# A change to a kernel

A Trainium2 kernel in raw Bass. Each change is traced through the code before it is run; then its result is given, and at the end why.

## The inputs

From the reference program:

~~~python
D_MODEL = 1024
BATCH = 1
SEQ = 256
DEPTH = 1
DEC_BATCH = 8
DEC_SEQ = 16
PAST_LEN = 256
CHUNK = 64
Q_BLOCK = 128
N_MEM = 256
H_MLA = 8
Q_LORA = 256
KV_LORA = 128
NOPE_DIM = 64
ROPE_DIM = 32
V_DIM = 64
ROPE_THETA = 10000.0
MLA_SCALE = (NOPE_DIM + ROPE_DIM) ** -0.5
H_FOX = 8
HD_FOX = 64
FOX_SCALE = HD_FOX ** -0.5
FORGET_BIAS_INIT = 3.0
H_MEM = 4
HD_MEM = 128
MEM_SCALE = HD_MEM ** -0.5
N_BRANCH = 3
N_EXPERTS = 64
TOP_K = 8
N_GROUPS = 8
TOPK_GROUPS = 4
D_EXPERT = 256
D_SHARED = 256
ROUTED_SCALE = 2.5
ALPHA = (2 * DEPTH) ** 0.25
BETA = (8 * DEPTH) ** -0.25
NORM_EPS = 1e-5
NEG_INF = -1e30
IN_WIDTHS = (Q_LORA, KV_LORA, ROPE_DIM, H_FOX * HD_FOX, H_FOX * HD_FOX, H_FOX * HD_FOX, H_FOX,
             H_MEM * HD_MEM, N_BRANCH * D_MODEL)
D_IN = sum(IN_WIDTHS)
kernel_name = "hybrid_mla_fox_memory_moe_stream_step"
~~~

The reference program's inputs, by name, type and shape:

~~~text
x_prompt: float32 [1, 256, 1024]
x_sample: float32 [8, 16, 1024]
mem_prompt: float32 [1, 256, 1024]
cache_mla_latent: float32 [1, 8, 256, 128]
cache_mla_krope: float32 [1, 8, 256, 32]
cache_fox_k: float32 [1, 8, 256, 8, 64]
cache_fox_v: float32 [1, 8, 256, 8, 64]
cache_fox_logf: float32 [1, 8, 256, 8]
cache_mem_k: float32 [1, 8, 256, 4, 128]
cache_mem_v: float32 [1, 8, 256, 4, 128]
ln1_g: float32 [1, 1024]
ln1_b: float32 [1, 1024]
w_in: float32 [1, 1024, 5544]
b_f: float32 [1, 8]
q_norm_g: float32 [1, 256]
w_q_up: float32 [1, 256, 768]
kv_norm_g: float32 [1, 128]
w_kv_up: float32 [1, 128, 1024]
w_mem_k: float32 [1, 1024, 512]
w_mem_v: float32 [1, 1024, 512]
w_br_mla: float32 [1, 512, 1024]
w_br_fox: float32 [1, 512, 1024]
w_br_mem: float32 [1, 512, 1024]
w_out: float32 [1, 1024, 1024]
ln2_g: float32 [1, 1024]
ln2_b: float32 [1, 1024]
w_router: float32 [1, 1024, 64]
router_bias: float32 [1, 64]
w_e_gate: float32 [1, 64, 1024, 256]
w_e_up: float32 [1, 64, 1024, 256]
w_e_down: float32 [1, 64, 256, 1024]
w_s_gate: float32 [1, 1024, 256]
w_s_up: float32 [1, 1024, 256]
w_s_down: float32 [1, 256, 1024]
~~~

## The kernel

This version passes the check below. Parts that the changes do not touch are left out, as marked.

~~~python
from contextlib import ExitStack
import numpy as np
import concourse.bass as bass
from concourse import mybir
F32 = mybir.dt.float32
I32 = mybir.dt.int32
ALU = mybir.AluOpType
ACT = mybir.ActivationFunctionType
AX = mybir.AxisListType.X
P = 128
D = 1024
KD = D // P
SEQ, NB, NQ, PAST, NMEM = 256, 8, 16, 256, 256
TT = 3
T = TT * P
H, HM = 8, 4
QL, KVL, RD, ND = 256, 128, 32, 64
CHUNK = 64
E, TOPK, NG, TG = 64, 8, 8, 4
FE = 256
CAP = 64
PAIRS = E // 2
MORE = T * TOPK // (CAP + 1) + 1
FIXED = 2
LAST = PAIRS + (MORE + 1) // 2
AHEAD = 3
COLS = 2 * (LAST + AHEAD)
ALPHA = 2.0 ** 0.25
EPS = 1e-5
NEG = -1e30
MLA_SCALE = float(96 ** -0.5)
FOX_SCALE = 0.125
MEM_SCALE = float(128 ** -0.5)
OFF = {}
# ... lines 35 to 38 left out
CST = {}
# ... lines 40 to 45 left out
NCST = _c
def constants():
    c = np.zeros((P, NCST), np.float32)
    def put(name, a):
        o, w = CST[name]
        c[:a.shape[0], o:o + w] = a
# ... lines 52 to 64 left out
    half = RD // 2
# ... lines 66 to 98 left out
    def both(name, col, n):
        w.append((name, 0, col, n))
        w.append((name, 4, col, n))
# ... lines 102 to 116 left out
def plan():
    U = units()
    s = []
    for j in range(TT):
        for half in range(2):
# ... lines 122 to 126 left out
        for half in range(2):
# ... lines 128 to 163 left out
    def gate_piece():
        n, k = pieces.pop(0)
        s.append(("P", "g", n) if k == KD - 2 else ("gpiece", n, k))
# ... lines 167 to 177 left out
                gate_piece()
        if 1 <= n <= n_u:
            s.append(("norm", n - 1))
        if 2 <= n <= n_u + 1:
            s.append(("T", "p", n - 2))
        if 3 <= n <= n_u + 2:
            s.append(("V", "o", n - 3))
        if n >= 4 and U[n - 4][0] == "mla":
            s.append(("V", "ov", n - 4))
    while pieces:
        gate_piece()
    for br in range(3):
        for cb in range(2):
            for j in range(TT):
                s.append(("V", "b", br, cb, j))
    for j in range(TT):
        for half in range(2):
            s.append(("T", "y", j, half))
    for j in range(TT):
# ... lines 197 to 216 left out
        for half in range(2):
            s.append(("V", "shd", j, half))
    return s
def build(nc, a, outs):
    U = units()
    PLAN = plan()
    WU = w_units()
    NW = 4
    pos_in = {}
    count = {"P": 0, "S": 0, "T": 0, "V": 0}
    for st in PLAN:
        if st[0] in count:
            pos_in[st] = count[st[0]]
            count[st[0]] += 1
    def done_at(*st):
        return pos_in[st] + 1
# ... lines 233 to 246 left out
    PROJ_STORES = 12
    first_of = {"lat": 0, "fk": 2, "fv": 4, "fq": 6, "mq": 8, "mk": 10, "mv": 12, "g": 14, "br": 26, "out": 32, "s_gate": 36, "s_up": 37, "s_down": 38}
    with ExitStack() as ctx:
        def region(name, cols):
            return ctx.enter_context(nc.sbuf_tensor(name, [P, cols], F32))
        def sem(name):
            return ctx.enter_context(nc.semaphore(name))
        class Space:
            def __init__(self, reg, cols, at=0):
                self.reg, self.cols, self.at = reg, cols, at
            def take(self, *shape):
                n = int(np.prod(shape))
                v = self.reg[:, self.at:self.at + n]
                self.at += n
                assert self.at <= self.cols, (self.at, self.cols)
                if len(shape) == 2:
                    v = v.rearrange("p (a b) -> p a b", b=shape[1])
                if len(shape) == 3:
                    v = v.rearrange("p (a b c) -> p a b c", b=shape[1], c=shape[2])
                return v
# ... lines 267 to 271 left out
        R_O = region("branch_out", o_cols)
        R_Y = region("merge", y_cols)
        R_W = region("weight_ring", w_cols)
        R_A = region("arena", a_cols)
        R_M = region("small", m_cols)
        idx = ctx.enter_context(nc.sbuf_tensor("idx", [P, 8], I32))
        table = ctx.enter_context(nc.sbuf_tensor("table", [1, 64], I32))
        def cc(name, rows=P):
            o, w = CST[name]
            return cst[0:rows, o:o + w]
# ... lines 282 to 284 left out
        oT = R_O[:, :].rearrange("p (r k t) -> p r k t", r=3, k=4)
        A = Space(R_A, a_cols)
# ... lines 287 to 305 left out
        OE = Space(R_O, o_cols)
        mem_sb = OE.take(2, D)
        memT = OE.take(KD, 256)
        YE = Space(R_Y, y_cols)
# ... lines 310 to 315 left out
        B = Space(R_A, a_cols, late)
# ... lines 317 to 319 left out
        mvc = [B.take(2, 512) for _ in range(2)]
        fkTc = B.take(4, 256)
        mkTc = B.take(4, 256)
        L = Space(lngb, lngb_cols)
# ... lines 324 to 329 left out
        Y = Space(R_Y, y_cols)
# ... lines 331 to 333 left out
        olat = [Y.take(P) for _ in range(2)]
        M = Space(R_M, m_cols)
# ... lines 336 to 345 left out
        FR = M.take(T)
        FX = M.take(256)
        LH = [M.take(256), Y.take(256)]
        qbd_mem = M.take(4, 32)
        mx = M.take(len(U))
        sm = M.take(len(U))
        rs = M.take(len(U))
# ... lines 353 to 357 left out
        G = Space(R_M, m_cols, mark_fr)
# ... lines 359 to 361 left out
        N = Space(R_Y, y_cols)
# ... lines 363 to 367 left out
        TGP = R_W[:, 6144:6144 + TT * COLS * 3].rearrange("p (j x) -> p j x", j=TT)
        tgp = TGP.rearrange("p j (e c) -> p j e c", c=3)
        t8 = N.take(TT, TOPK)
        wsum = N.take(TT)
        counts, chunks, first, more_n = (N.take(1) for _ in range(4))
        over = N.take(5)
        offs = N.take(48)
        since, is_in, begun, shift = (N.take(48) for _ in range(4))
        pcol = [N.take(TT, 6) for _ in range(2)]
        info = N.take(4, 2)
        empty = N.take(1)
        XO = Space(R_O, o_cols)
        onehot = [XO.take(TT, 2, CAP) for _ in range(2)]
        after_onehot = XO.at
        xgT = [XO.take(KD, P) for _ in range(2)]
        sil = XO.take(256)
        hid = XO.take(256)
        hidT = XO.take(2, P)
        xg = [R_M[:, mark_fr:mark_fr + D], lngb[:, 0:D]]
        yo = [R_W[:, i * D:(i + 1) * D] for i in range(2)]
        zeros = lngb[:, 0:D]
        SH = Space(R_O, o_cols, after_onehot)
# ... lines 390 to 397 left out
        gates_dram = nc.dram_tensor("gates", (6 * TT, P, 512), F32, kind="Internal").ap()
        x1_dram = nc.dram_tensor("x1_rows", (T, D), F32, kind="Internal").ap()
        sum_dram = nc.dram_tensor("sum", (2 * T, D), F32, kind="Internal").ap()
        sum_rows = sum_dram[0:T].rearrange("(j p) d -> p j d", p=P)
        more_rows = sum_dram[T:2 * T].rearrange("(j p) d -> p j d", p=P)
        ps = {r: [ctx.enter_context(nc.psum_tensor(f"ps_{r}{i}", [P, 512], F32)) for i in range(2)] for r in "PSTV"}
        done = {r: sem(f"{r}_done") for r in "PSTV"}
        free = {r: sem(f"{r}_free") for r in "PSTV"}
# ... lines 406 to 428 left out
        norm_ready = sem("norm_ready")
# ... lines 430 to 452 left out
        dst_ready = sem("dst_ready")
# ... lines 454 to 466 left out
        down_free = sem("down_free")
        rows_stored = sem("rows_stored")
        rows_free = sem("rows_free")
# ... lines 470 to 484 left out
        }
        def rowblocks(m, k0, nk, c0, n):
            return m[k0 * P:(k0 + nk) * P, c0:c0 + n].rearrange("(k p) n -> p k n", p=P)
        def unit_stage(n):
            return U[n][4], U[n][5] // P
        def if_more(eng):
            eng.wait_ge(flag_ready, 1)
            n = eng.value_load(table[0:1, 48:49], min_val=0, max_val=MORE)
            return eng.If(n > 2 * FIXED)
        HEAD = (PAIRS + FIXED) // 2
# ... lines 495 to 511 left out
        def _(sp):
# ... lines 513 to 526 left out
            def load_more(n):
                load_pair(n, n % 2, [sp.value_load(table[0:1, i:i + 1], min_val=0, max_val=E - 1)
                                     for i in (2 * (n - PAIRS), 2 * (n - PAIRS) + 1)])
# ... lines 530 to 546 left out
            for n in range(14, 14 + NW):
                w_load(sp, n)
            def wait_unit(kind, b, ring):
                n = next(i for i, u in enumerate(U) if u[:3] == (kind, "s", b))
                sp.wait_ge(done[ring], done_at("V", "o", n))
# ... lines 552 to 557 left out
            for b in range(NB):
                if b >= 2:
                    wait_unit("mla", b - 2, "V")
                sp.dma_start(latc[b % 2], a["cache_mla_latent"][0, b].rearrange("(t p) c -> p t c", p=P)).then_inc(vcache["lat"][b % 2], 16)
                sp.dma_start(krc[b % 2], a["cache_mla_krope"][0, b].rearrange("(t p) c -> p t c", p=P)).then_inc(vcache["lat"][b % 2], 16)
# ... lines 563 to 571 left out
                if b >= 2:
                    wait_unit("mem", b - 2, "V")
                sp.dma_start(mvc[b % 2], a["cache_mem_v"][0, b].rearrange("(t p) h c -> p t (h c)", p=P)).then_inc(vcache["mv"][b % 2], 16)
            for n in range(first_of["br"], len(WU)):
                w_load(sp, n)
# ... lines 577 to 608 left out
        def store_pair(eng, name, src):
            eng.dma_start(flat_out("p_" + name, 2), src[:, 0:2, :]).then_inc(stored, 16)
            eng.dma_start(flat_out("s_" + name, 1), src[:, 2:3, :]).then_inc(stored, 16)
        def flat_out(name, nj):
            o = outs[name]
            nd = len(o.shape)
            if nd == 4:
                return o.rearrange("o b s c -> (o b s) c").rearrange("(j p) c -> p j c", p=P)
            return o.rearrange("o b s h c -> (o b s) (h c)").rearrange("(j p) c -> p j c", p=P)
        @block.gpsimd
        def _(pool):
# ... lines 620 to 642 left out
            def gather(n, q):
                pool.wait_ge(idx_ready, n + 1)
                if not isinstance(n, int) or n >= 2:
                    pool.wait_ge(xg_turned, 2 * n - 2)
                pool.sem_inc(gathers_started, 1)
                pool.indirect_dma_start(xg[q], None, x1_dram, bass.IndirectOffsetOnAxis(ap=idx[:, q:q + 1], axis=0),
                                        bounds_check=T - 1, oob_is_err=False).then_inc(xg_loaded[q], 16)
            def scatter(n, q):
                pool.wait_ge(down_free, 2 * n + 4)
                pool.wait_ge(dst_ready, n + 1)
                pool.sem_inc(scatters_started, 1)
                pool.indirect_dma_start(sum_dram, bass.IndirectOffsetOnAxis(ap=idx[:, 2 + q:3 + q], axis=0), yo[q], None,
                                        bounds_check=2 * T - 1, oob_is_err=False, compute_op=ALU.add).then_inc(rows_stored, 16)
                pool.wait_ge(rows_stored, 16 * (n + 1))
                pool.sem_inc(rows_free, 1)
            def pairs(lo, hi):
                with pool.Fori(lo, hi) as i:
                    for q in range(2):
                        gather(i * 2 + q + 2, q)
                        scatter(i * 2 + q, q)
# ... lines 663 to 675 left out
        def _(pe):
            mm = nc.tensor.matmul
            def bank(st):
                n = pos_in[st]
                if n >= 2:
                    pe.wait_ge(free[st[0]], n - 1)
                return ps[st[0]][n % 2]
            def w_wait(n):
                s = n % NW
                per = [32 if WU[m][0] == "lat" else 16 for m in range(n + 1) if m % NW == s]
                pe.wait_ge(w_loaded[s], sum(per))
                return wring[:, s]
            def tr(out, in_, n):
                return nc.tensor.transpose(out, in_, ident[0:n, 0:n])
            def tok_major(st, first, src, j, w):
                out = bank(st)
                for k in range(KD):
                    if k % 4 == 0:
                        slot = w_wait(first + k // 4)
                    last = mm(out[:, 0:w], src[:, k, j * P:(j + 1) * P], slot[:, k % 4, 0:w], start=(k == 0), stop=(k == KD - 1))
                last.then_inc(done["P"], 1)
            def feat_major(st, first, m):
                out = bank(st)
                for k in range(KD):
                    if k % 4 == 0:
                        slot = w_wait(first + k // 4)
                    last = mm(out[:, 0:T], slot[:, k % 4, m * P:(m + 1) * P], xT[:, k, :], start=(k == 0), stop=(k == KD - 1))
                last.then_inc(done["P"], 1)
# ... lines 704 to 739 left out
            def values(n):
# ... lines 741 to 750 left out
                            v = latc[i % 2][:, t, :] if t < 2 else latn[:, 2, :]
                        last = mm(out[:, 0:P], v, pt[:, t * P:(t + 1) * P], start=(t == 0), stop=(t == nk - 1))
                elif kind == "fox" and g == "p":
                    h0 = (i % 2) * 64
                    for t in range(nk):
                        last = mm(out[h0:h0 + 64, 0:P], fv_tok[:, t, i * 64:(i + 1) * 64], pt[:, t * P:(t + 1) * P],
                                  start=(t == 0), stop=(t == nk - 1))
                elif kind == "fox":
                    pe.wait_ge(vcache["fv"][i % 2], 16 * (i // 2 + 1))
                    for m in range(4):
                        for t in range(nk):
                            v = fvc[i % 2][:, t, m * P:(m + 1) * P] if t < 2 else fv_tok[:, 2, m * P:(m + 1) * P]
                            last = mm(out[:, m * 32:(m + 1) * 32], v, pt[:, t * P + m * 32:t * P + (m + 1) * 32],
                                      start=(t == 0), stop=(t == nk - 1))
                elif g == "p":
                    for t in range(nk):
                        last = mm(out[:, 0:P], mv_tok[:, t, i * P:(i + 1) * P], pt[:, t * P:(t + 1) * P],
                                  start=(t == 0), stop=(t == nk - 1))
                else:
                    pe.wait_ge(vcache["mv"][i % 2], 16 * (i // 2 + 1))
                    for m in range(HM):
                        for t in range(nk):
                            last = mm(out[:, m * NQ:(m + 1) * NQ], mvc[i % 2][:, t, m * P:(m + 1) * P],
                                      pt[:, t * P + m * 32:t * P + m * 32 + NQ], start=(t == 0), stop=(t == nk - 1))
                last.then_inc(done["V"], 1)
            def gate_products(n, k0):
                st = ("P", "g", n)
                out = bank(st) if k0 == 0 else ps["P"][pos_in[st] % 2]
                slot = w_wait(first_of["g"] + (n // TT) * 2 + k0 // 4)
                j = n % TT
                for k in (k0, k0 + 1):
                    last = mm(out[:, :], xT[:, k, j * P:(j + 1) * P], slot[:, k % 4, :], start=(k == 0), stop=(k == KD - 1))
                if k0 == KD - 2:
                    last.then_inc(done["P"], 1)
            def slot_tokens(n, par):
                pe.wait_ge(onehot_built, n + 1)
                for j in range(TT):
                    last = mm(ps["S"][0][:, 0:6], onehot[par][:, j].rearrange("p h c -> p (h c)"), pcol[par][:, j, :],
                              start=(j == 0), stop=(j == TT - 1))
                last.then_inc(slots_done, 1)
            def more_chunks():
                pe.wait_ge(mask_ready, 1)
                for j in range(TT):
                    last = mm(ps["S"][1][0:E, 0:1], mask[:, j, :], cc("ones")[:, 0:1], start=(j == 0), stop=(j == TT - 1))
                last.then_inc(slots_done, 1)
                pe.wait_ge(chunks_ready, 1)
                mm(ps["S"][1][0:E, 0:1], cc("strict")[0:E, 0:E], chunks[0:E, :], start=True, stop=True).then_inc(slots_done, 1)
                pe.wait_ge(begun_ready, 1)
                mm(ps["S"][1][:, 0:48], cc("ones")[0:E, 0:P], shift[0:E, :], start=True, stop=True)
                mm(ps["S"][0][0:1, 0:48], cc("tok")[0:E, 0:1], is_in[0:E, :], start=True, stop=True)
                mm(ps["S"][0][0:1, 48:49], cc("ones")[0:E, 0:1], chunks[0:E, :], start=True, stop=True).then_inc(slots_done, 1)
            pe.wait_ge(cst_loaded, 16)
            for st in PLAN:
                ring, key = st[0], st[1:]
                if ring == "T":
# ... lines 806 to 864 left out
                        for m in range(4):
                            last = tr(out[:, m * P:(m + 1) * P], src[:, t, m * P:(m + 1) * P], P)
                    elif key[0] == "p":
                        n = key[1]
                        rows, nk = unit_stage(n)
                        pe.wait_ge(norm_ready, n + 1)
                        out = bank(st)
                        for t in range(nk):
                            last = tr(out[:, t * P:t * P + rows], prob[n % 3][0:rows, t * P:(t + 1) * P], rows)
                    elif key[0] == "y":
                        _, j, half = key
                        pe.wait_ge(free["V"], done_at("V", "b", 2, 1, 2))
                        out = bank(st)
                        for k in range(4):
                            kk = half * 4 + k
                            last = tr(out[:, k * P:(k + 1) * P], y[:, j, kk * P:(kk + 1) * P], P)
                    elif key[0] == "x1":
                        _, j, half = key
                        pe.wait_ge(x1_ready, j + 1)
# ... lines 884 to 888 left out
                elif ring == "P":
# ... lines 890 to 894 left out
                    elif key[0] in ("mk", "mv"):
                        pe.wait_ge(free["T"], done_at("T", "mem", 1, 1))
                        tok_major(st, first_of[key[0]], memT, key[1], 512)
                    elif key[0] in ("fq", "mq"):
# ... lines 899 to 941 left out
                elif ring == "V":
# ... lines 943 to 965 left out
                            last = mm(out[h0:h0 + 64, 0:P], w_kv[:, i * P + 64:(i + 1) * P], olat[key[1] % 2], start=True, stop=True)
                        else:
                            for h in range(H):
                                h0 = (h % 2) * 64
                                last = mm(out[h0:h0 + 64, (h // 2) * NQ:(h // 2 + 1) * NQ], w_kv[:, h * P + 64:(h + 1) * P],
                                          olat[key[1] % 2][:, h * NQ:(h + 1) * NQ], start=True, stop=True)
                        last.then_inc(done["V"], 1)
                    elif key[0] == "b":
                        _, br, cb, j = key
                        pe.wait_ge(free["V"], done_at("V", "o", len(U) - 1))
                        slot = w_wait(first_of["br"] + br * 2 + cb)
                        out = bank(st)
                        for k in range(4):
                            last = mm(out[:, :], oT[:, br, k, j * P:(j + 1) * P], slot[:, k, :], start=(k == 0), stop=(k == 3))
                        last.then_inc(done["V"], 1)
                    elif key[0] == "out":
                        _, j, half = key
                        pe.wait_ge(free["T"], done_at("T", "y", j, 1))
                        out = bank(st)
# ... lines 985 to 997 left out
                    elif key[0] == "pos":
# ... lines 999 to 1001 left out
                        for jj in range(j):
                            mm(out[:, 0:E], cc("ones")[:, 0:P], mask[:, jj, :], start=(jj == 0), stop=False)
                        mm(out[:, 0:E], cc("strict"), mask[:, j, :], start=(j == 0), stop=True).then_inc(done["V"], 1)
                    elif key[0] == "shd":
                        _, j, half = key
# ... lines 1007 to 1013 left out
            def turn(n, q, count):
                pe.wait_ge(xg_loaded[q], 16 * count)
                if not isinstance(n, int):
                    pe.wait_ge(xgT_ready, 2 * n)
                xv = xg[q].rearrange("c (d k) -> c k d", k=KD)
                for half in range(2):
                    for k in range(4):
                        last = nc.tensor.transpose(ps["T"][half][:, k * P:(k + 1) * P], xv[:, half * 4 + k, :], ident)
                    last.then_inc(xg_turned, 1)
            def pair(i, q):
                n = i * 2 + q
                pe.wait_ge(xgT_ready, 2 * n + 2)
                pe.wait_ge(gate_loaded[q], 32 * (i + 1))
                for k in range(KD):
                    for h in range(2):
                        last = mm(ps["P"][0][h * CAP:(h + 1) * CAP, 0:256], xgT[q][:, k, h * CAP:(h + 1) * CAP], ew_gate[2 * q + h][:, k, :],
                                  start=(k == 0), stop=(k == KD - 1))
                last.then_inc(gate_done, 1)
                pe.wait_ge(up_loaded2[q], 32 * (i + 1))
                for k in range(KD):
                    for h in range(2):
                        last = mm(ps["P"][1][h * CAP:(h + 1) * CAP, 0:256], xgT[q][:, k, h * CAP:(h + 1) * CAP], ew_up[2 * q + h][:, k, :],
                                  start=(k == 0), stop=(k == KD - 1))
                last.then_inc(up_done, 1)
                turn(n + 1, 1 - q, i + 1 + q)
                pe.wait_ge(hid_ready, n + 1)
                for m in range(2):
                    last = nc.tensor.transpose(ps["S"][1][:, m * P:(m + 1) * P], hid.rearrange("c (f m) -> c m f", m=2)[:, m, :], ident)
                last.then_inc(hid_turned, 1)
                slot_tokens(n + 2, q)
                pe.wait_ge(down_loaded[q], 32 * (i + 1))
                pe.wait_ge(hidT_ready, n + 1)
                pe.wait_ge(down_free, 2 * n + 2)
                for half in range(2):
                    for m in range(2):
                        for h in range(2):
                            last = mm(ps["V"][half][h * CAP:(h + 1) * CAP, :], hidT[:, m, h * CAP:(h + 1) * CAP],
                                      ew_down[2 * q + h][:, m, half * 512:(half + 1) * 512], start=(m == 0), stop=(m == 1))
                    last.then_inc(down_done, 1)
# ... lines 1053 to 1063 left out
        def _(act):
            chain = [0]
            def link(ins):
                chain[0] += 1
                ins.then_inc(act_step, 1)
                act.wait_ge(act_step, chain[0])
            gates = {"made": 0, "stored": 0}
            def store_gates():
                n = gates["stored"]
                if n < gates["made"]:
                    act.wait_ge(gate_ready, n + 1)
                    act.dma_start(gates_dram[n], estage).then_inc(gates_stored, 16)
                    gates["stored"] += 1
# ... lines 1077 to 1080 left out
            for st in PLAN:
# ... lines 1082 to 1130 left out
                elif ring == "V" and key[0] == "b":
                    n = (key[1] * 2 + key[2]) * TT + key[3]
                    if n == 0:
                        store_gates()
                        act.wait_ge(gates_stored, 16 * 6 * TT)
                        act.wait_ge(free["V"], done_at("V", "o", len(U) - 1))
                        for m in range(2):
                            act.dma_start(egate[m], gates_dram[m]).then_inc(gates_loaded[m], 16)
# ... lines 1139 to 1141 left out
                elif ring == "rms":
                    act.wait_ge(sq_ready, 1)
                    link(fn(rst[:, 0:3], ssq[:, 0:3], ACT.Ln, bias=eps, scale=1.0 / QL))
                    link(fn(rst[:, 3:6], ssq[:, 3:6], ACT.Ln, bias=eps, scale=1.0 / KVL))
                    fn(rst[:, :], rst[:, :], ACT.Exp, scale=-0.5).then_inc(rstd_ready, 1)
                    act.wait_ge(nz_ready, 1)
                    link(fn(lft[:, 2, :], lft[:, 1, :], ACT.Exp))
                    fn(lft[:, 3, :], lft[:, 2, :], ACT.Ln, bias=one).then_inc(lse_ready, 1)
                elif ring == "S":
                    n = key[0]
# ... lines 1152 to 1155 left out
                    fn(prob[n % 3][0:rows, 0:nk * P], ps["S"][n % 2][0:rows, 0:nk * P], ACT.Exp, bias=mx[0:rows, n:n + 1],
                       accum_out=sm[0:rows, n:n + 1]).then_inc(exp_ready, 1)
                    store_gates()
                elif ring == "ln1stats":
                    j = key[0]
                    act.wait_ge(lnv_ready, j + 1)
                    link(fn(rst[:, j:j + 1], rt[:, 0, 2 * j + 1:2 * j + 2], ACT.Ln, bias=eps))
                    fn(rst[:, j:j + 1], rst[:, j:j + 1], ACT.Exp, scale=-0.5).then_inc(rstd1_ready, 1)
                elif st == ("V", "shd", TT - 1, 1):
                    act.wait_ge(free["V"], done_at(*st))
                    act.dma_start(sum_rows, x_sb).then_inc(sum_begun, 16)
                elif st == ("V", "router", 2):
                    act.wait_ge(z_ready, 1)
                    fn(sel, sc, ACT.Exp, scale=-1.0).then_inc(ez_ready, 1)
            def pair(n, q):
                act.wait_ge(gate_done, n + 1)
                fn(sil, ps["P"][0][:, 0:256], ACT.Silu).then_inc(silu_ready, 1)
                act.wait_ge(rows_free, n + 1)
                for half in range(2):
                    act.wait_ge(down_done, 2 * n + half + 1)
                    fn(yo[q][:, half * 512:(half + 1) * 512], ps["V"][half][:, :], ACT.Copy, scale=info[:, q, 1:2])\
                        .then_inc(down_free, 1)
            act.sem_inc(down_free, 2)
            with act.Fori(0, HEAD) as i:
                for q in range(2):
                    pair(i * 2 + q, q)
            with if_more(act):
                with act.Fori(HEAD, LAST // 2) as i:
                    for q in range(2):
                        pair(i * 2 + q, q)
            for j in range(TT):
                act.wait_ge(lnv_ready, TT + j + 1)
                link(fn(rst[:, j:j + 1], rt[:, 0, 2 * j + 1:2 * j + 2], ACT.Ln, bias=eps))
                fn(rst[:, j:j + 1], rst[:, j:j + 1], ACT.Exp, scale=-0.5).then_inc(rstd1_ready, 1)
        @block.vector
        def _(dve):
            V = nc.vector
            steps = {dve_step: 0, more_step: 0}
            now = [dve_step]
            def link(ins):
                steps[now[0]] += 1
                ins.then_inc(now[0], 1)
                dve.wait_ge(now[0], steps[now[0]])
            dve.wait_ge(cst_loaded, 16)
            def rope(out, src, cos, sin, t):
                a1, a2 = src[..., 0:16], src[..., 16:32]
                link(V.tensor_tensor(t[0], a1, cos, ALU.mult))
                link(V.tensor_tensor(t[1], a2, sin, ALU.mult))
                link(V.tensor_tensor(out[..., 0:16], t[0], t[1], ALU.subtract))
                link(V.tensor_tensor(t[0], a1, sin, ALU.mult))
                link(V.tensor_tensor(t[1], a2, cos, ALU.mult))
                link(V.tensor_tensor(out[..., 16:32], t[0], t[1], ALU.add))
            def prep(n):
# ... lines 1209 to 1214 left out
                if kind == "fox" and (g == "s" or q == 0):
                    dve.wait_ge(free["V"], done_at("V", "c", i if g == "s" else "p"))
                if kind == "fox" and g == "p" and q == 0:
                    link(V.tensor_scalar(LH[i % 2], FX, cc("oh")[:, i:i + 1], None, ALU.mult))
# ... lines 1219 to 1237 left out
            def norm_stats(j):
                st6 = rt[:, 1, 16 * j:16 * j + 12]
                link(V.bn_stats(st6[:, 0:6], x_sb[:, j, 0:512]))
                link(V.bn_stats(st6[:, 6:12], x_sb[:, j, 512:D]))
                V.bn_aggr(rt[:, 0, 2 * j:2 * j + 2], st6).then_inc(lnv_ready, 1)
            def norm_apply(j, base, ready):
                dve.wait_ge(rstd1_ready, base + j + 1)
                xv = x_sb[:, j, :]
                link(V.tensor_scalar(xv, xv, rt[:, 0, 2 * j:2 * j + 1], rst[:, j:j + 1], ALU.subtract, ALU.mult))
                link(V.tensor_tensor(xv, xv, lngb[:, 0:D], ALU.mult))
                V.tensor_tensor(xv, xv, lngb[:, D:2 * D], ALU.add).then_inc(ready, 1)
            def route():
                link(V.memset(TGP, 0.0))
# ... lines 1251 to 1267 left out
                link(V.tensor_tensor(rep, rep, cc("before").unsqueeze(1).to_broadcast([P, TT, E]), ALU.mult))
# ... lines 1269 to 1298 left out
            def tables():
                dve.wait_ge(free["V"], done_at("V", "pos", TT - 1))
                link(V.scalar_tensor_tensor(rep, tmp3, 1.0, mask, ALU.add, ALU.mult))
                link(V.memset(tgp[:, :, :, 2], -1.0))
                link(V.tensor_scalar(tgp[:, :, 0:E, 2], rep, -1.0, None, ALU.add))
            def more_chunks():
                dve.wait_ge(slots_done, 1)
                link(V.tensor_copy(counts[0:E], ps["S"][1][0:E, 0:1]))
                link(V.tensor_scalar(over[0:E], cc("chunks", E), counts[0:E], None, ALU.is_lt))
                V.tensor_reduce(chunks[0:E], over[0:E], AX, ALU.add).then_inc(chunks_ready, 1)
                dve.wait_ge(slots_done, 2)
                link(V.tensor_copy(first[0:E], ps["S"][1][0:E, 0:1]))
# ... lines 1311 to 1315 left out
                dve.wait_ge(slots_done, 3)
                V.tensor_copy(table[0:1, 0:49], ps["S"][0][0:1, 0:49]).then_inc(flag_ready, 1)
                link(V.tensor_scalar(offs, ps["S"][1][:, 0:48], 4096.0, None, ALU.add))
            def more_columns(lo, hi):
                dve.wait_ge(flag_ready, 1)
                for i in range(lo, hi):
                    e = dve.value_load(table[0:1, i:i + 1], min_val=0, max_val=E - 1)
                    ins = V.tensor_copy(tgp[:, :, E + i:E + i + 1, :].rearrange("p j o c -> p j (o c)"),
                                        tgp[:, :, bass.ds(e, 1), :].rearrange("p j o c -> p j (o c)"))
                link(ins)
                at = tgp[:, :, E + lo:E + hi, 2]
                link(V.tensor_tensor(at, at, offs[:, lo:hi].unsqueeze(1).to_broadcast([P, TT, hi - lo]), ALU.subtract))
            def build_onehot(n, par):
                V.tensor_copy(pcol[par], tgp[:, :, bass.ds(2 * n, 2), :].rearrange("p j h c -> p j (h c)")).then_inc(column_copied, 1)
                dve.wait_ge(column_copied, n + 1)
                iota = cc("iota").unsqueeze(1).to_broadcast([P, 2, CAP])
                for j in range(TT):
                    pos = pcol[par][:, j, :].rearrange("p (h c) -> p h c", c=3)[:, :, 2:3].to_broadcast([P, 2, CAP])
                    ins = V.tensor_tensor(onehot[par][:, j], iota, pos, ALU.is_equal)
                ins.then_inc(onehot_built, 1)
            def copy_slots(n, par):
                dve.wait_ge(slots_done, n + 4)
                out = ps["S"][0]
                V.tensor_scalar(empty, out[:, 0:1], 0.0, cc("unused"), ALU.is_equal, ALU.mult).then_inc(empty_found, 1)
                V.tensor_copy(info[0:CAP, par, 1:2], out[0:CAP, 1:2])
                V.tensor_copy(info[CAP:P, par, 1:2], out[CAP:P, 4:5])
                dve.wait_ge(empty_found, n + 1)
                V.scalar_tensor_tensor(info[:, par, 0:1], out[:, 0:1], -1.0, empty, ALU.add, ALU.add).then_inc(info_ready, 1)
                dve.wait_ge(info_ready, n + 1)
                V.tensor_copy(idx[:, par:par + 1], info[:, par, 0:1]).then_inc(idx_ready, 1)
            for st in PLAN:
                ring, key = st[0], st[1:]
                if ring == "T":
# ... lines 1349 to 1378 left out
                        V.tensor_copy(latTc.rearrange("p (t c) -> p t c", t=2), src4[:, 0:2, :])
                        last = V.tensor_copy(krTc[0:RD].rearrange("p (t c) -> p t c", t=2), src4[0:RD, 2:4, :])
                    elif key[0] in ("cfk", "cmk"):
                        _, b, t = key
                        kd = "fox" if key[0] == "cfk" else "mem"
                        n = next(i for i, u in enumerate(U) if u[:3] == (kd, "s", b))
                        dve.wait_ge(done["S"], n - 2)
                        dst = fkTc if key[0] == "cfk" else mkTc
                        last = V.tensor_copy(dst[:, :, t * P:(t + 1) * P], src4)
                    elif key[0] == "p":
                        n = key[1]
                        rows, nk = unit_stage(n)
                        if n >= 2:
                            dve.wait_ge(done["V"], done_at("V", "o", n - 2))
                        if rows == P:
                            last = V.tensor_copy(pT[n % 2][:, 0:nk * P], src[:, 0:nk * P])
                        else:
                            last = V.tensor_copy(pT[n % 2].rearrange("p (t r) -> p t r", t=3)[:, 0:nk, 0:rows],
                                                 src4[:, 0:nk, 0:rows])
                    last.then_inc(free["T"], 1)
                elif ring == "P" and key[0] == "g":
                    dve.wait_ge(free["P"], done_at(*st))
                    e = estage
                    link(V.tensor_scalar(e, e, 1.0, None, ALU.add))
                    V.reciprocal(e, e).then_inc(gate_ready, 1)
                elif ring == "rms":
                    dve.wait_ge(free["P"], done_at("P", "lat", 2))
# ... lines 1406 to 1447 left out
                    rows, nk = unit_stage(n)
                    dve.wait_ge(done["S"], n + 1)
                    V.tensor_reduce(mx[0:rows, n:n + 1], ps["S"][n % 2][0:rows, 0:nk * P], AX, ALU.max, negate=True)\
                        .then_inc(max_ready, 1)
                elif ring == "norm":
                    n = key[0]
                    rows, nk = unit_stage(n)
                    dve.wait_ge(exp_ready, n + 1)
                    dve.sem_inc(free["S"], 1)
                    link(V.reciprocal(rs[0:rows, n:n + 1], sm[0:rows, n:n + 1]))
                    pv = prob[n % 3][0:rows, 0:nk * P]
                    V.tensor_scalar(pv, pv, rs[0:rows, n:n + 1], None, ALU.mult).then_inc(norm_ready, 1)
                elif ring == "V":
                    dve.wait_ge(done["V"], done_at(*st))
                    src = ps["V"][pos_in[st] % 2]
                    if key[0] == "c":
                        w = 256 if key[1] == "p" else T
                        if key[1] == "p":
                            link(V.memset(FX, 1.0))
# ... lines 1467 to 1469 left out
                        else:
                            n = next(i for i, u in enumerate(U) if u[:3] == ("fox", "s", key[1]))
                            dve.wait_ge(done["S"], n - 2)
                            q0 = 256 + NQ * key[1]
                            V.tensor_copy(FX[32:40, 0:NQ], src[32:40, q0:q0 + NQ])
                        last = V.tensor_copy(FR[0:32, 0:w], src[0:32, 0:w])
                    elif key[0] == "o":
                        kind, g, i, q, rows, keys = U[key[1]]
                        if kind == "mla":
                            if key[1] >= 2 and U[key[1] - 2][0] == "mla":
                                dve.wait_ge(done["V"], done_at("V", "ov", key[1] - 2))
                            elif g == "s" and i > 0:
                                dve.wait_ge(done["V"], done_at("V", "ov", key[1] - 3))
                            last = V.tensor_copy(olat[key[1] % 2], src[:, 0:P])
                        elif g == "p":
                            br = 1 if kind == "fox" else 2
                            h0, hn, blkk = ((i % 2) * 64, 64, i // 2) if kind == "fox" else (0, P, i)
                            last = V.tensor_copy(oT[h0:h0 + hn, br, blkk, q * P:(q + 1) * P], src[h0:h0 + hn, 0:P])
                        elif kind == "fox":
                            sv = src[:, 0:P].rearrange("p (m c) -> p m c", m=4)
                            ts = slice(256 + NQ * i, 256 + NQ * (i + 1))
                            V.tensor_copy(oT[0:64, 1, :, ts], sv[0:64, :, 0:NQ])
                            last = V.tensor_copy(oT[64:P, 1, :, ts], sv[64:P, :, NQ:2 * NQ])
                        else:
                            ts = slice(256 + NQ * i, 256 + NQ * (i + 1))
                            last = V.tensor_copy(oT[:, 2, :, ts], src[:, 0:64].rearrange("p (m c) -> p m c", m=4))
                    elif key[0] == "ov":
                        kind, g, i, q, rows, keys = U[key[1]]
                        if g == "p":
                            h0 = (i % 2) * 64
                            last = V.tensor_copy(oT[h0:h0 + 64, 0, i // 2, q * P:(q + 1) * P], src[h0:h0 + 64, 0:P])
                        else:
                            ts = slice(256 + NQ * i, 256 + NQ * (i + 1))
                            last = V.tensor_copy(oT[:, 0, :, ts], src[:, 0:64].rearrange("p (m c) -> p m c", m=4))
                    elif key[0] == "b":
# ... lines 1505 to 1556 left out
            def take_turned(n, par):
                for half in range(2):
                    dve.wait_ge(xg_turned, 2 * n + half + 1)
                    V.tensor_copy(xgT[par][:, half * 4:half * 4 + 4, :], ps["T"][half][:, :].rearrange("p (k c) -> p k c", k=4)).then_inc(xgT_ready, 1)
            def pair(n, q):
                dve.wait_ge(silu_ready, n + 1)
                dve.wait_ge(up_done, n + 1)
                V.tensor_tensor(hid, sil, ps["P"][1][:, 0:256], ALU.mult).then_inc(hid_ready, 1)
                dve.wait_ge(hid_turned, n + 1)
                V.tensor_copy(hidT.rearrange("p m c -> p (m c)"), ps["S"][1][:, 0:256]).then_inc(hidT_ready, 1)
                take_turned(n + 1, 1 - q)
                dve.wait_ge(down_free, 2 * n + 4)
                V.tensor_tensor(idx[:, 2 + q:3 + q], info[:, q, 0:1], cc("second"), ALU.add).then_inc(dst_ready, 1)
                copy_slots(n + 2, q)
                build_onehot(n + 3, 1 - q)
            take_turned(0, 0)
            more_columns(0, 10)
            build_onehot(2, 0)
            with dve.Fori(0, HEAD) as i:
                for q in range(2):
                    pair(i * 2 + q, q)
            with if_more(dve):
# ... lines 1579 to 1593 left out
_INS = ["x_prompt", "x_sample", "mem_prompt", "cache_mla_latent", "cache_mla_krope", "cache_fox_k", "cache_fox_v",
# ... lines 1595 to 1597 left out
_OUTS = [("y_prompt", (1, 256, 1024)), ("y_sample", (8, 16, 1024)), ("p_mla_latent", (1, 1, 256, 128)),
# ... lines 1599 to 1602 left out
def kernel(**inputs):
# ... lines 1604 to 1607 left out
    for name in _INS:
        v = np.ascontiguousarray(inputs[name])
        arrays[name] = v
        a[name] = nc.dram_tensor(name, v.shape, F32, kind="ExternalInput").ap()
    arrays["consts"] = constants()
    a["consts"] = nc.dram_tensor("consts", (P, NCST), F32, kind="ExternalInput").ap()
    outs = {n: nc.dram_tensor(n, s, F32, kind="ExternalOutput").ap() for n, s in _OUTS}
# ... lines 1615 to 1618 left out
~~~

## The check

Each version is built for the chip and then run in the instruction-level simulator with its race detector on. The run must end, and the outputs must be finite and agree with the reference within bounds. A version can fail by a data race, a semaphore race, a deadlock, NaN or inf, wrong values, a read of memory that it has not written, or a refusal by the build. The simulator fills memory that was never written with NaN and refuses most reads of bytes that still belong to an earlier tile. The race detector takes semaphore waits and drains, with what follows from them, as order. Queue order serves between TensorE's matmuls and transposes, except in the row-tile case below; on another engine it does not order a compute instruction's write after an earlier compute instruction's read, whatever the distance. It also counts as data races, when nothing orders them, two engines on one PSUM bank and 32-partition quadrant, reads included; two matmuls from different row tiles of one tiling mode into one bank and quadrant; and two Pool instructions in which different Q7 cores both read or both write the same 16 partitions, the cores being counted from each operand's start partition. A wait on an engine's compute instruction covers its earlier compute instructions. Most reads of SBUF or PSUM bytes last written under another tensor's name are refused, padding included.

## Change 1, to the kernel above

~~~diff
--- before.py
+++ after.py
@@ -184,6 +184,8 @@
             s.append(("V", "o", n - 3))
         if n >= 4 and U[n - 4][0] == "mla":
             s.append(("V", "ov", n - 4))
+        elif n >= 4 and U[n - 4][1] == "s":
+            s.append(("T", "o", n - 4))
     while pieces:
         gate_piece()
     for br in range(3):
@@ -376,6 +378,7 @@
         pcol = [N.take(TT, 6) for _ in range(2)]
         info = N.take(4, 2)
         empty = N.take(1)
+        weight = N.take(2)
         XO = Space(R_O, o_cols)
         onehot = [XO.take(TT, 2, CAP) for _ in range(2)]
         after_onehot = XO.at
@@ -757,10 +760,10 @@
                                   start=(t == 0), stop=(t == nk - 1))
                 elif kind == "fox":
                     pe.wait_ge(vcache["fv"][i % 2], 16 * (i // 2 + 1))
-                    for m in range(4):
-                        for t in range(nk):
+                    for t in range(nk):
+                        for m in range(4):
                             v = fvc[i % 2][:, t, m * P:(m + 1) * P] if t < 2 else fv_tok[:, 2, m * P:(m + 1) * P]
-                            last = mm(out[:, m * 32:(m + 1) * 32], v, pt[:, t * P + m * 32:t * P + (m + 1) * 32],
+                            last = mm(out[m * 32:(m + 1) * 32, 0:P], pt[:, t * P + m * 32:t * P + (m + 1) * 32], v,
                                       start=(t == 0), stop=(t == nk - 1))
                 elif g == "p":
                     for t in range(nk):
@@ -768,10 +771,10 @@
                                   start=(t == 0), stop=(t == nk - 1))
                 else:
                     pe.wait_ge(vcache["mv"][i % 2], 16 * (i // 2 + 1))
-                    for m in range(HM):
-                        for t in range(nk):
-                            last = mm(out[:, m * NQ:(m + 1) * NQ], mvc[i % 2][:, t, m * P:(m + 1) * P],
-                                      pt[:, t * P + m * 32:t * P + m * 32 + NQ], start=(t == 0), stop=(t == nk - 1))
+                    for t in range(nk):
+                        for m in range(HM):
+                            last = mm(out[m * 32:(m + 1) * 32, 0:P], pt[:, t * P + m * 32:t * P + (m + 1) * 32],
+                                      mvc[i % 2][:, t, m * P:(m + 1) * P], start=(t == 0), stop=(t == nk - 1))
                 last.then_inc(done["V"], 1)
             def gate_products(n, k0):
                 st = ("P", "g", n)
@@ -871,6 +874,10 @@
                         out = bank(st)
                         for t in range(nk):
                             last = tr(out[:, t * P:t * P + rows], prob[n % 3][0:rows, t * P:(t + 1) * P], rows)
+                    elif key[0] == "o":
+                        pe.wait_ge(free["V"], done_at("V", "o", key[1]))
+                        out = bank(st)
+                        last = tr(out[:, 0:P], olat[key[1] % 2], P)
                     elif key[0] == "y":
                         _, j, half = key
                         pe.wait_ge(free["V"], done_at("V", "b", 2, 1, 2))
@@ -972,7 +979,7 @@
                         last.then_inc(done["V"], 1)
                     elif key[0] == "b":
                         _, br, cb, j = key
-                        pe.wait_ge(free["V"], done_at("V", "o", len(U) - 1))
+                        pe.wait_ge(free["T"], done_at("T", "o", len(U) - 1))
                         slot = w_wait(first_of["br"] + br * 2 + cb)
                         out = bank(st)
                         for k in range(4):
@@ -1170,10 +1177,10 @@
             def pair(n, q):
                 act.wait_ge(gate_done, n + 1)
                 fn(sil, ps["P"][0][:, 0:256], ACT.Silu).then_inc(silu_ready, 1)
-                act.wait_ge(rows_free, n + 1)
+                act.wait_ge(dst_ready, n + 1)
                 for half in range(2):
                     act.wait_ge(down_done, 2 * n + half + 1)
-                    fn(yo[q][:, half * 512:(half + 1) * 512], ps["V"][half][:, :], ACT.Copy, scale=info[:, q, 1:2])\
+                    fn(yo[q][:, half * 512:(half + 1) * 512], ps["V"][half][:, :], ACT.Copy, scale=weight[:, q:q + 1])\
                         .then_inc(down_free, 1)
             act.sem_inc(down_free, 2)
             with act.Fori(0, HEAD) as i:
@@ -1385,6 +1392,15 @@
                         dve.wait_ge(done["S"], n - 2)
                         dst = fkTc if key[0] == "cfk" else mkTc
                         last = V.tensor_copy(dst[:, :, t * P:(t + 1) * P], src4)
+                    elif key[0] == "o":
+                        kind, g, i, q, rows, keys = U[key[1]]
+                        sv = src[:, 0:P].rearrange("p (m c) -> p m c", m=4)
+                        ts = slice(256 + NQ * i, 256 + NQ * (i + 1))
+                        if kind == "fox":
+                            V.tensor_copy(oT[0:64, 1, :, ts], sv[0:64, :, 0:NQ])
+                            last = V.tensor_copy(oT[64:P, 1, :, ts], sv[64:P, :, NQ:2 * NQ])
+                        else:
+                            last = V.tensor_copy(oT[:, 2, :, ts], sv[:, :, 0:NQ])
                     elif key[0] == "p":
                         n = key[1]
                         rows, nk = unit_stage(n)
@@ -1454,6 +1470,9 @@
                     rows, nk = unit_stage(n)
                     dve.wait_ge(exp_ready, n + 1)
                     dve.sem_inc(free["S"], 1)
+                    if U[n][1] == "s" and U[n][0] != "mla":
+                        V.reciprocal(rs[0:rows, n:n + 1], sm[0:rows, n:n + 1]).then_inc(norm_ready, 1)
+                        continue
                     link(V.reciprocal(rs[0:rows, n:n + 1], sm[0:rows, n:n + 1]))
                     pv = prob[n % 3][0:rows, 0:nk * P]
                     V.tensor_scalar(pv, pv, rs[0:rows, n:n + 1], None, ALU.mult).then_inc(norm_ready, 1)
@@ -1476,23 +1495,21 @@
                     elif key[0] == "o":
                         kind, g, i, q, rows, keys = U[key[1]]
                         if kind == "mla":
-                            if key[1] >= 2 and U[key[1] - 2][0] == "mla":
+                            if g == "p" and key[1] >= 2:
                                 dve.wait_ge(done["V"], done_at("V", "ov", key[1] - 2))
                             elif g == "s" and i > 0:
-                                dve.wait_ge(done["V"], done_at("V", "ov", key[1] - 3))
+                                dve.wait_ge(done["T"], done_at("T", "o", key[1] - 2))
                             last = V.tensor_copy(olat[key[1] % 2], src[:, 0:P])
                         elif g == "p":
                             br = 1 if kind == "fox" else 2
                             h0, hn, blkk = ((i % 2) * 64, 64, i // 2) if kind == "fox" else (0, P, i)
                             last = V.tensor_copy(oT[h0:h0 + hn, br, blkk, q * P:(q + 1) * P], src[h0:h0 + hn, 0:P])
-                        elif kind == "fox":
-                            sv = src[:, 0:P].rearrange("p (m c) -> p m c", m=4)
-                            ts = slice(256 + NQ * i, 256 + NQ * (i + 1))
-                            V.tensor_copy(oT[0:64, 1, :, ts], sv[0:64, :, 0:NQ])
-                            last = V.tensor_copy(oT[64:P, 1, :, ts], sv[64:P, :, NQ:2 * NQ])
                         else:
-                            ts = slice(256 + NQ * i, 256 + NQ * (i + 1))
-                            last = V.tensor_copy(oT[:, 2, :, ts], src[:, 0:64].rearrange("p (m c) -> p m c", m=4))
+                            if kind == "mem":
+                                dve.wait_ge(done["V"], done_at("V", "ov", key[1] - 2))
+                            elif i > 0:
+                                dve.wait_ge(done["T"], done_at("T", "o", key[1] - 2))
+                            last = V.tensor_scalar(olat[key[1] % 2], src[:, 0:P], rs[:, key[1]:key[1] + 1], None, ALU.mult)
                     elif key[0] == "ov":
                         kind, g, i, q, rows, keys = U[key[1]]
                         if g == "p":
@@ -1565,8 +1582,9 @@
                 dve.wait_ge(hid_turned, n + 1)
                 V.tensor_copy(hidT.rearrange("p m c -> p (m c)"), ps["S"][1][:, 0:256]).then_inc(hidT_ready, 1)
                 take_turned(n + 1, 1 - q)
-                dve.wait_ge(down_free, 2 * n + 4)
-                V.tensor_tensor(idx[:, 2 + q:3 + q], info[:, q, 0:1], cc("second"), ALU.add).then_inc(dst_ready, 1)
+                dve.wait_ge(rows_free, n + 1)
+                V.tensor_tensor(idx[:, 2 + q:3 + q], info[:, q, 0:1], cc("second"), ALU.add)
+                V.tensor_copy(weight[:, q:q + 1], info[:, q, 1:2]).then_inc(dst_ready, 1)
                 copy_slots(n + 2, q)
                 build_onehot(n + 3, 1 - q)
             take_turned(0, 0)
~~~

### Trace

1. Hunks in order.
 - plan: adds ("T","o",n-4) for sample units that are not mla. Touches ring T counts.
 - weight = N.take(2): two columns in R_Y.
 - values(), fox and mem sample: operands swapped. Output is now `out[m*32:(m+1)*32, 0:P]`, t outside, m inside, one V bank.
 - PE ring T: transpose of olat[n%2] into a T bank, after free["V"].
 - PE "b": waits on free["T"] of the last ("T","o") instead of free["V"].
 - ACT pair: waits dst_ready instead of rows_free; scale is weight[:, q].
 - DVE ring T "o": writes oT from the T bank.
 - DVE norm: sample fox/mem only take the reciprocal, then `continue`.
 - DVE V "o": new waits, olat scaled by rs.
 - DVE pair: waits rows_free, writes idx[:, 2+q] and then weight[:, q].

2. Plan. For unit n, V o comes at step n+3 and T o at step n+4. For the last unit n_u-1 the step is n_u+3. The loop's bound is left out, so whether that step is reached is not settled by printed lines. The bound `n <= n_u + 2` on V o suggests a loop that runs further, and no printed line contradicts it.

3. Matmuls. For fox, t=0 issues m=0..3 with start at partitions 0, 32, 64, 96, then t=1, 2 without start. Four accumulation groups are open in one bank. Would one start clear another? The Trainium skill's PSUM page states that the zero region is the bank times the quadrants written, and each m has its own quadrant, so they are independent. The contraction is 128 partitions in all four, so they are column tiles and not row tiles; different column tiles may share a bank on disjoint partitions. K=128 with 32 stationary columns and 128 moving columns is legal.

4. Layout. Row m*32+r of out is the score row; its 128 columns are features of block m. After the transpose, column m*32+r holds row m*32+r. Fox takes sv[0:64, m, 0:16] and sv[64:128, m, 16:32], heads 2m and 2m+1, as the old code did. Mem takes sv[:, :, 0:16]. The values agree.

5. Padding rows. `rs[:, key[1]:key[1] + 1]` reads 128 partitions while the reciprocal writes rs[0:rows]. If mem's rows were below 128, unwritten bytes would be read. `qbd_mem = M.take(4, 32)` fits 4*32 = 128 rows, but units is left out, so this stays unproved. Nothing printed makes it a fault.

6. rs read after write on VectorE. The reciprocal increments norm_ready; PE's T p waits norm_ready >= n+1, later the V o matmul increments done["V"], and DVE waits on that before the scaling. The order is closed through PE. Normalising after the product instead of before gives the same mathematics.

7. olat reuse, order mla, fox, mem per batch. Mla b at n waits T o n-2, which is fox b-1. Fox b waits T o n-2, mem b-1. Mem b waits V ov n-2, mla b. Each is the last reader of the same parity buffer. T o n-2 sits at step n+2 and V o n at n+3, so PE has it queued before; PE's T o waits only free["V"] of step n+1. No cycle arises. For the first sample units the older ov matmuls precede the awaited done["V"].

8. "b" on PE. free["T"] of T o last is incremented by DVE after all V o, ov and oT copies, and a wait covers earlier instructions. y is written only after those products, hence after the last olat transpose. ACT still starts the egate loads on free["V"] of the last V o; egate's place is left out, so whether it overlaps olat cannot be told.

9. Expert loop, ACT side. Pair n waits `dst_ready, n + 1`. DVE gives it after `rows_free, n + 1`, the same wait that ACT had. Is there a cycle? Pool's scatter n waits down_free 2n+4 and dst_ready n+1, and its rows_free serves later pairs, as before. For n=0 rows_free must be at least 1 from an initial increment; ACT needed the same value, so the count is consistent.

10. weight. ACT reads weight[:, q] after dst_ready n+1, whose increment is on the copy itself. DVE overwrites it at n+2 after rows_free n+3, granted once scatter n has seen down_free 2n+4, so ACT's reads of pair n are over. Closed. idx[:, 2+q] is likewise closed by the scatter's completion.

11. info. Formerly ACT read info[:, q, 1:2] and DVE waited down_free 2n+4 before `copy_slots(n + 2, q)`; that wait is removed. Now the reader is DVE: `V.tensor_copy(weight[:, q:q + 1], info[:, q, 1:2]).then_inc(dst_ready, 1)`. What stands between it and the next write of that column?
 - copy_slots(n+2, q): `dve.wait_ge(slots_done, n + 6)`,
 - the `empty` instruction, incrementing empty_found,
 - `V.tensor_copy(info[0:CAP, par, 1:2], out[0:CAP, 1:2])` and its CAP:P twin,
 - only then `dve.wait_ge(empty_found, ...)`.
 No wait on dst_ready exists on DVE.

12. Could slots_done carry the order? At n=0, slots_done 6 comes from PE's slot_tokens(2, 0), which waits onehot_built >= 3. That is build_onehot(2, 0), issued before the loop, earlier than the weight copy. In the middle, n=7, slots_done 13 comes from slot_tokens(9), which waits onehot_built 10, from build_onehot(9) at the end of DVE pair 6. PE's other waits before it (xgT_ready, hid_ready of pair n, hid turned) come from DVE instructions ahead of the weight copy. PE waits down_free only 2n+2 and only after slot_tokens. Thus no increment implies that the weight copy of pair n finished.

13. Does the same queue suffice? The check states that outside TensorE queue order does not order a compute instruction's write after an earlier compute instruction's read, whatever the distance. The column info[:, q, 0:1] is safe: its write follows the empty_found wait, and that instruction comes after the idx read. The column 1:2 writes come before that wait, and have nothing. So info[0:64, 0, 1:2] is read by pair 0's weight copy and written by copy_slots(2, 0) unordered, on every schedule.

14. Weighing. The race on info[:, q, 1:2] follows from printed lines, in the first pair and in all later ones. The plan's loop end, the mem rows and egate's location remain open behind left-out lines and rank below. The forecast is a data race reported on VectorE between the weight copy and the next slot copy into info.

Verdict before the run: it fails with a data race (chance of passing: 6 in 100).

### Result

The version failed with a data race.

~~~text
RaceCondition: Single-core race (core 0)
WRITE(merge) without proper synchronization with prior op READ(merge) which is DVE instruction #798, but this WRITE is only synchronized with DVE instructions through #793.
Prior Instruction I-6928 : DVE TensorCopy out=[dt.float32@merge_set+2289:[[3072, 128], [1, 1]]] in=[dt.float32@merge_set+2281:[[3072, 128], [1, 1]]]  update:S[dst_ready]++1
Current Instruction I-6933 : DVE TensorCopy out=[dt.float32@merge_set+2281:[[3072, 64], [1, 1]]] in=[dt.float32@ps_S0_set+1:[[512, 64], [1, 1]]] 
~~~

## Trying a fix

Steps 11 to 13 already found this fault. READ(merge), #798, is the weight copy from info at merge+2281; WRITE(merge), I-6933, is copy_slots' info[0:CAP, par, 1:2] copy, ordered only through #793. Both info copies must follow the existing empty_found wait, which covers the earlier weight copy.

~~~diff
--- before.py
+++ after.py
@@ -1345,7 +1345,7 @@
                 out = ps["S"][0]
                 V.tensor_scalar(empty, out[:, 0:1], 0.0, cc("unused"), ALU.is_equal, ALU.mult).then_inc(empty_found, 1)
+                dve.wait_ge(empty_found, n + 1)
                 V.tensor_copy(info[0:CAP, par, 1:2], out[0:CAP, 1:2])
                 V.tensor_copy(info[CAP:P, par, 1:2], out[CAP:P, 4:5])
-                dve.wait_ge(empty_found, n + 1)
                 V.scalar_tensor_tensor(info[:, par, 0:1], out[:, 0:1], -1.0, empty, ALU.add, ALU.add).then_inc(info_ready, 1)
                 dve.wait_ge(info_ready, n + 1)
~~~

The empty instruction stands behind the weight copy on VectorE, so waiting for its empty_found increment completes that read before either half of info is rewritten. The later info_ready increment still covers both copies before their next reader. No count, space or new wait is added, so a deadlock from the patch is unlikely. The remaining risk is a second fault after the expert loop, in left-out lines that relied on the removed down_free wait. Chance of passing: 85 in 100.

The patched version passed the check.

The run confirms that the reorder closes the race and that no second fault shows in the simulator; the patched version was not run on a chip. The patch cures the fault and keeps the whole change, giving up only the two `info` copies' overlap with the `empty_found` wait. "Both info copies must follow the existing empty_found wait" is too strong: any wait ahead of them that covers the weight copy would serve.

## Why change 1 failed

The deciding rule is the check's: outside TensorE, queue order does not order a compute instruction's write after an earlier compute instruction's read. In the passing kernel ACT read `info`, and `dve.wait_ge(down_free, 2 * n + 4)` protected it. The change made VectorE the reader and dropped that wait.

Harm on a chip is unclear: the Trainium skill calls this queue strict FIFO and measures stale reads after writes, which is the other direction.

The trace in hindsight. Steps 11 to 13 decided it. Step 13 also held the cure: it finds column 0:1 safe because its write follows the `empty_found` wait, and the patched version gives column 1:2 the same place.

Two details are wrong without changing the forecast. Step 12 lists "hid turned" among PE's waits, but PE gives `hid_turned` itself, and it leaves out `xg_loaded`, which comes from Pool's gather and not from DVE, and the waits on `gate_loaded` and `up_loaded2`. Step 7 says that PE's T o waits only on `free["V"]`, but `bank(st)` also waits on `free["T"]`. Recounted: `more_chunks` gives three increments, so `slot_tokens(2, 0)` brings `slots_done` to 6 and `slot_tokens(9)` to 13, with `onehot_built` 10 coming from pair 6.

Steps 2, 5 and 8 left the plan's end, the mem rows and `egate` open. The patched version keeps those lines, so in the simulator they do no damage; the run having started also shows that `done_at("T", "o", len(U) - 1)` exists. Step 7's order mla, fox, mem rested on the left-out units, and steps 9 and 10 on an unseen initial `rows_free`; the pass is consistent with both.

To carry over. When a change moves a buffer's last read from one engine to the engine that rewrites it and drops the cross-engine wait, check that a wait reached before the rewrite covers the new read itself; VectorE queue order does not serve in this check.
